# Overlapping the cross-attention output projection and the last FFN down-projection with their post-norms, with residual adds moved to GpSimd

A Trainium2 kernel in raw Bass, reviewed for correctness before it was run.

## The reference

~~~python
import jax, jax.numpy as jnp
from jax import lax
import numpy as np
D_MODEL = 1024
BATCH = 1
SEQ = 1024
DEPTH = 1
N_MEM = 256
ATTN_HEADS = 8
ATTN_KV_HEADS = 2
ATTN_HEAD_DIM = 64
ATTN_WIDTH = ATTN_HEADS * ATTN_HEAD_DIM
ATTN_KV_WIDTH = ATTN_KV_HEADS * ATTN_HEAD_DIM
WINDOW = 128
BLOCK = 128
RET_HEADS = 4
RET_HEAD_DIM = 128
RET_WIDTH = RET_HEADS * RET_HEAD_DIM
RET_CHUNK = 128
MIX_WIDTH = ATTN_WIDTH + RET_WIDTH
IN_COLS = ATTN_WIDTH + 2 * ATTN_KV_WIDTH + 4 * RET_WIDTH
XA_HEADS = 4
XA_HEAD_DIM = D_MODEL // XA_HEADS
D_FF = -(-(8 * D_MODEL) // (3 * 256)) * 256
ROPE_THETA = 10000.0
EPS = 1e-6
kernel_name = "hybrid_swa_retention_memxattn_block"
def rms_norm(x, w):
    xf = x.astype(jnp.float32)
    y = xf * lax.rsqrt(jnp.mean(xf * xf, axis=-1, keepdims=True) + EPS)
    return (y * w.astype(jnp.float32)).astype(x.dtype)
def rope(x):
    S, d = x.shape[1], x.shape[-1]
    inv_freq = ROPE_THETA ** (-jnp.arange(0, d, 2, dtype=jnp.float32) / d)
    ang = jnp.arange(S, dtype=jnp.float32)[:, None] * inv_freq[None, :]
    cos = jnp.cos(ang)[None, :, None, :]
    sin = jnp.sin(ang)[None, :, None, :]
    xf = x.astype(jnp.float32)
    x1, x2 = xf[..., : d // 2], xf[..., d // 2:]
    return jnp.concatenate([x1 * cos - x2 * sin, x1 * sin + x2 * cos], axis=-1).astype(x.dtype)
def window_attention(q, k, v, sink):
    B, S = q.shape[0], q.shape[1]
    nb = S // BLOCK
    G = ATTN_HEADS // ATTN_KV_HEADS
    qb = q.reshape(B, nb, BLOCK, ATTN_KV_HEADS, G, ATTN_HEAD_DIM)
    pad = ((0, 0), (BLOCK, BLOCK), (0, 0), (0, 0))
    kp = jnp.pad(k, pad).reshape(B, nb + 2, BLOCK, ATTN_KV_HEADS, ATTN_HEAD_DIM)
    vp = jnp.pad(v, pad).reshape(B, nb + 2, BLOCK, ATTN_KV_HEADS, ATTN_HEAD_DIM)
    kw = jnp.concatenate([kp[:, :-2], kp[:, 1:-1], kp[:, 2:]], axis=2)
    vw = jnp.concatenate([vp[:, :-2], vp[:, 1:-1], vp[:, 2:]], axis=2)
    s = jnp.einsum('bnqhgd,bnkhd->bhgnqk', qb, kw).astype(jnp.float32) * (ATTN_HEAD_DIM ** -0.5)
    blk = jnp.arange(nb)[:, None, None]
    qpos = blk * BLOCK + jnp.arange(BLOCK)[None, :, None]
    kpos = (blk - 1) * BLOCK + jnp.arange(3 * BLOCK)[None, None, :]
    valid = (jnp.abs(qpos - kpos) <= WINDOW) & (kpos >= 0) & (kpos < S)
    s = jnp.where(valid, s, -jnp.inf)
    sk = sink.astype(jnp.float32).reshape(ATTN_KV_HEADS, G)[None, :, :, None, None, None]
    m = jnp.maximum(jnp.max(s, axis=-1, keepdims=True), sk)
    p = jnp.exp(s - m)
    p = p / (jnp.sum(p, axis=-1, keepdims=True) + jnp.exp(sk - m))
    o = jnp.einsum('bhgnqk,bnkhd->bnqhgd', p.astype(v.dtype), vw)
    return o.reshape(B, S, ATTN_WIDTH)
def retention_scan(q, k, v, log_gamma, strict):
    C = q.shape[3]
    idx = jnp.arange(C, dtype=jnp.float32)
    diff = idx[:, None] - idx[None, :]
    mask = (diff > 0) if strict else (diff >= 0)
    lg = log_gamma[:, None, None]
    dmask = jnp.where(mask[None], jnp.exp(jnp.where(mask[None], diff[None], 0.0) * lg), 0.0)
    s = jnp.einsum('bhncd,bhnmd->bhncm', q, k) * dmask[None, :, None].astype(q.dtype)
    intra = jnp.einsum('bhncm,bhnme->bhnce', s, v)
    k_dec = k * jnp.exp((C - 1 - idx)[None, :] * log_gamma[:, None])[None, :, None, :, None].astype(k.dtype)
    kv = jnp.einsum('bhncd,bhnce->nbhde', k_dec, v)
    chunk_decay = jnp.exp(C * log_gamma).astype(kv.dtype)[None, :, None, None]
    def step(state, kv_n):
        return state * chunk_decay + kv_n, state
    _, prev = lax.scan(step, jnp.zeros_like(kv[0]), kv)
    q_dec = q * jnp.exp((idx + 1)[None, :] * log_gamma[:, None])[None, :, None, :, None].astype(q.dtype)
    inter = jnp.einsum('bhncd,nbhde->bhnce', q_dec, prev)
    return intra + inter
def retention(q, k, v, g, decay_fwd, decay_bwd, gn_w):
    B, S = q.shape[0], q.shape[1]
    N = S // RET_CHUNK
    q = rope(q)
    k = rope(k) * (RET_HEAD_DIM ** -0.5)
    def chunk(t):
        return t.transpose(0, 2, 1, 3).reshape(B, RET_HEADS, N, RET_CHUNK, RET_HEAD_DIM)
    lg_f = jax.nn.log_sigmoid(decay_fwd.astype(jnp.float32))
    lg_b = jax.nn.log_sigmoid(decay_bwd.astype(jnp.float32))
    y_f = retention_scan(chunk(q), chunk(k), chunk(v), lg_f, False).reshape(B, RET_HEADS, S, RET_HEAD_DIM)
    y_b = retention_scan(chunk(q[:, ::-1]), chunk(k[:, ::-1]), chunk(v[:, ::-1]), lg_b, True)
    y_b = y_b.reshape(B, RET_HEADS, S, RET_HEAD_DIM)[:, :, ::-1]
    y = (y_f + y_b).transpose(0, 2, 1, 3).astype(jnp.float32)
    mu = jnp.mean(y, axis=-1, keepdims=True)
    var = jnp.mean(jnp.square(y - mu), axis=-1, keepdims=True)
    yn = ((y - mu) * lax.rsqrt(var + EPS)).reshape(B, S, RET_WIDTH) * gn_w.astype(jnp.float32)
    return (jax.nn.silu(g.astype(jnp.float32)) * yn).astype(g.dtype)
def setup_inputs(seed: int = 0) -> dict:
    key = jax.random.key(seed)
    ks = jax.random.split(key, 24)
    f32 = jnp.float32
    def w(k, shape, fan_in):
        return jax.random.normal(k, shape, f32) * (fan_in ** -0.5)
    def gain(k, n):
        return 1.0 + 0.05 * jax.random.normal(k, (DEPTH, n), f32)
    base = 1.0 - jnp.exp2(-5.0 - jnp.arange(RET_HEADS, dtype=f32))
    base_logit = jnp.log(base / (1.0 - base))
    return {
        "x": jax.random.normal(ks[0], (BATCH, SEQ, D_MODEL), f32),
        "mem": jax.random.normal(ks[1], (BATCH, N_MEM, D_MODEL), f32),
        "norm_mix_pre": gain(ks[2], D_MODEL),
        "norm_mix_post": gain(ks[3], D_MODEL),
        "w_in": w(ks[4], (DEPTH, D_MODEL, IN_COLS), D_MODEL),
        "attn_sink": 0.5 * jax.random.normal(ks[5], (DEPTH, ATTN_HEADS), f32),
        "attn_out_norm": gain(ks[6], ATTN_WIDTH),
        "ret_decay_fwd": base_logit[None] + 0.1 * jax.random.normal(ks[7], (DEPTH, RET_HEADS), f32),
        "ret_decay_bwd": base_logit[None] + 0.1 * jax.random.normal(ks[8], (DEPTH, RET_HEADS), f32),
        "ret_gn": gain(ks[9], RET_WIDTH),
        "w_out": w(ks[10], (DEPTH, MIX_WIDTH, D_MODEL), MIX_WIDTH),
        "norm_xa_pre": gain(ks[11], D_MODEL),
        "norm_xa_post": gain(ks[12], D_MODEL),
        "norm_mem": gain(ks[13], D_MODEL),
        "xa_wq": w(ks[14], (DEPTH, D_MODEL, D_MODEL), D_MODEL),
        "xa_wkv": w(ks[15], (DEPTH, D_MODEL, 2 * D_MODEL), D_MODEL),
        "xa_wo": w(ks[16], (DEPTH, D_MODEL, D_MODEL), D_MODEL),
        "norm_ffn_pre": gain(ks[17], D_MODEL),
        "norm_ffn_post": gain(ks[18], D_MODEL),
        "ffn_w_gu": w(ks[19], (DEPTH, D_MODEL, 2 * D_FF), D_MODEL),
        "ffn_w_down": w(ks[20], (DEPTH, D_FF, D_MODEL), D_FF),
    }
def reference(x, mem, norm_mix_pre, norm_mix_post, w_in, attn_sink, attn_out_norm,
              ret_decay_fwd, ret_decay_bwd, ret_gn, w_out, norm_xa_pre, norm_xa_post,
              norm_mem, xa_wq, xa_wkv, xa_wo, norm_ffn_pre, norm_ffn_post,
              ffn_w_gu, ffn_w_down):
    B, S, _ = x.shape
    M = mem.shape[1]
    o_k = ATTN_WIDTH
    o_v = o_k + ATTN_KV_WIDTH
    o_r = o_v + ATTN_KV_WIDTH
    for l in range(DEPTH):
        h = rms_norm(x, norm_mix_pre[l])
        z = h @ w_in[l]
        aq = z[..., :o_k].reshape(B, S, ATTN_HEADS, ATTN_HEAD_DIM)
        ak = z[..., o_k:o_v].reshape(B, S, ATTN_KV_HEADS, ATTN_HEAD_DIM)
        av = z[..., o_v:o_r].reshape(B, S, ATTN_KV_HEADS, ATTN_HEAD_DIM)
        rq, rk, rv, rg = jnp.split(z[..., o_r:], 4, axis=-1)
        a = window_attention(rope(aq), rope(ak), av, attn_sink[l])
        a = rms_norm(a, attn_out_norm[l])
        r = retention(rq.reshape(B, S, RET_HEADS, RET_HEAD_DIM),
                      rk.reshape(B, S, RET_HEADS, RET_HEAD_DIM),
                      rv.reshape(B, S, RET_HEADS, RET_HEAD_DIM),
                      rg, ret_decay_fwd[l], ret_decay_bwd[l], ret_gn[l])
        mix = jnp.concatenate([a, r], axis=-1) @ w_out[l]
        x = x + rms_norm(mix, norm_mix_post[l])
        h = rms_norm(x, norm_xa_pre[l])
        mn = rms_norm(mem, norm_mem[l])
        q = (h @ xa_wq[l]).reshape(B, S, XA_HEADS, XA_HEAD_DIM)
        kv = (mn @ xa_wkv[l]).reshape(B, M, 2, XA_HEADS, XA_HEAD_DIM)
        s = jnp.einsum('bshd,bmhd->bhsm', q, kv[:, :, 0]).astype(jnp.float32) * (XA_HEAD_DIM ** -0.5)
        p = jax.nn.softmax(s, axis=-1).astype(x.dtype)
        xo = jnp.einsum('bhsm,bmhd->bshd', p, kv[:, :, 1]).reshape(B, S, D_MODEL) @ xa_wo[l]
        x = x + rms_norm(xo, norm_xa_post[l])
        h = rms_norm(x, norm_ffn_pre[l])
        gate, up = jnp.split(h @ ffn_w_gu[l], 2, axis=-1)
        f = (jax.nn.silu(gate) * up) @ ffn_w_down[l]
        x = x + rms_norm(f, norm_ffn_post[l])
    return x
_drawn_inputs = setup_inputs
def setup_inputs(seed=0):
    import zlib
    import numpy as np
    out = dict(_drawn_inputs(seed))
    spreads = {}
    factors = {'attn_sink': 8.0, 'ret_gn': 2.868}
    for name, (base, spread) in spreads.items():
        noise = np.random.default_rng([zlib.crc32(name.encode()), seed]).standard_normal(out[name].shape)
        drawn = base * np.exp(spread * noise) if base else spread * noise
        out[name] = __import__('jax').numpy.asarray(drawn.astype(out[name].dtype))
    for name, factor in factors.items():
        out[name] = (out[name] * factor).astype(out[name].dtype)
    return out
~~~

## The kernel before

This version passed the check below.

Parts that the change does not touch are left out, as marked.

~~~python
from contextlib import ExitStack
import concourse.bass as bass
from concourse import mybir
import numpy as np
F32 = mybir.dt.float32
F32R = mybir.dt.float32r
ALU = mybir.AluOpType
ACT = mybir.ActivationFunctionType
AX = mybir.AxisListType
P = 128
D = 1024
S = 1024
NT = S // P
NK = D // P
N_MEM = 256
NM = N_MEM // P
AH, AKV, AD = 8, 2, 64
G = AH // AKV
RH, RD = 4, 128
XH, XD = 4, 256
DFF = 2816
EPS = 1e-6
MASKED = -1e30
C_Q, C_K, C_V = 0, AH * AD, AH * AD + AKV * AD
C_RQ = C_V + AKV * AD
C_RK, C_RV, C_RG = C_RQ + RH * RD, C_RQ + 2 * RH * RD, C_RQ + 3 * RH * RD
IN_COLS = C_RG + RH * RD
ZP = 8
ZW = IN_COLS // ZP
A_SCALE = AD ** -0.5
R_SCALE = RD ** -0.5
X_SCALE = XD ** -0.5
RING = 4
FG = 256
NG = DFF // FG
U_Z = 0
U_O = U_Z + ZP * NK
U_KV = U_O + 2 * NK
U_Q = U_KV + 4 * NK
U_XO = U_Q + 2 * NK
U_F = U_XO + 2 * NK
U_END = U_F + NG * (NK + 4)
TURNED = dict(x=0, qk=16, c=42, mem=58, h2=62, k=78, h3=82)
ACT_EV = dict(x=0, z=16, qk=80, c=93, o=109, mem=125, h2=129, kv=145, k=153, q=157, xo=173, h3=189, end=205)
DVE_EV = dict(x=0, qk=16, c=29, mem=45, h2=49, h3=65, end=81)
TILES = dict(z=0, o=56, kv=70, q=74, xo=88, f=102)
ROPE_A = 9 * NT
ROPE_R = ROPE_A + 5 * NT
F_EV = DVE_EV["end"] + 4
I_H2, I_H3, I_END = 18, 34, 50
SEQ = [("post", 0)] + [step for t in range(1, NT) for step in (("post", t), ("pre", t - 1))] + [("pre", NT - 1)]
# ... lines 52 to 81 left out
def build(nc, x, mem, norm_mix_pre, norm_mix_post, w_in, attn_sink, attn_out_norm, ret_decay_fwd,
# ... lines 83 to 85 left out
    with ExitStack() as ctx:
        def sb(name, shape, dt=F32):
            return ctx.enter_context(nc.sbuf_tensor(name, shape, dt))
        def sem(name):
            return ctx.enter_context(nc.semaphore(name))
        def overlay(*layouts):
            made = {}
            for n, layout in enumerate(layouts):
                with ExitStack() as inner:
                    use = ctx if n == len(layouts) - 1 else inner
                    for name, shape, dt in layout:
                        made[name] = use.enter_context(nc.sbuf_tensor(name, shape, dt))
# ... lines 98 to 131 left out
        H = overlay(
# ... lines 133 to 141 left out
        Z = overlay(
            [("z", [P, NT, IN_COLS], F32), ("ropet", [P, 2 * NT * (AD // 2 + RD // 2)], F32),
             ("rope_a", [P, D], F32), ("rope_b", [P, D], F32)],
            [("z_1", [P, NT, IN_COLS], F32), ("junk_c", [P, 1536], F32), ("qtab", [P, RH, 2, P], F32),
             ("pTw", [P, G, 3 * P], F32)],
            [("z_2", [P, NT, IN_COLS], F32), ("junk_d", [P, 1536], F32), ("qtab_1", [P, RH, 2, P], F32),
             ("powers", [P, 4 * P], F32)],
            [("x1_1", [P, NT, D], F32), ("y_1", [P, NT, D], F32), ("vM_1", [P, NM, D], F32), ("kM_1", [P, NK, N_MEM], F32),
             ("m_hi", [P, NK, N_MEM], F32R), ("m_lo", [P, NK, N_MEM], F32R), ("mem_t", [P, NM, D], F32)],
            [("x1_2", [P, NT, D], F32), ("y_2", [P, NT, D], F32), ("vM_2", [P, NM, D], F32), ("kM_2", [P, NK, N_MEM], F32),
             ("pTx", [P, NM, XH, 512], F32), ("px", [P, 2, XH, N_MEM], F32)],
            [("x1_3", [P, NT, D], F32), ("qX", [P, NK, S], F32)],
            [("x1_4", [P, NT, D], F32), ("y_4", [P, NT, D], F32), ("f_hi", [P, 2, 2, S], F32R),
             ("f_lo", [P, 2, 2, S], F32R), ("gs", [P, 4, 512], F32)],
            [("x1", [P, NT, D], F32), ("y", [P, NT, D], F32), ("vM", [P, NM, D], F32), ("kM", [P, NK, N_MEM], F32),
             ("free_1", [P, 4096], F32), ("junk", [P, D], F32), ("free_2", [P, D], F32)],
        )
        z, ropet, rope_a, rope_b, junk_c, qtab, pTw, powers = (
            Z[n] for n in ("z", "ropet", "rope_a", "rope_b", "junk_c", "qtab", "pTw", "powers"))
        m_hi, m_lo, mem_t, pTx, px, qX, f_hi, f_lo, gs, x1, y, vM, kM, junk = (
            Z[n] for n in ("m_hi", "m_lo", "mem_t", "pTx", "px", "qX", "f_hi", "f_lo", "gs", "x1", "y", "vM", "kM", "junk"))
        kst = mem_t
        na, nr = NT * AD // 2, NT * RD // 2
        rt = ropet[:, :]
        cos_a = rt[:, 0:na].rearrange("p (t d) -> p t d", t=NT)
        sin_a = rt[:, na:2 * na].rearrange("p (t d) -> p t d", t=NT)
        cos_r = rt[:, 2 * na:2 * na + nr].rearrange("p (t d) -> p t d", t=NT)
        sin_r = rt[:, 2 * na + nr:2 * na + 2 * nr].rearrange("p (t d) -> p t d", t=NT)
        ps = ctx.enter_context(nc.psum_tensor("ps", [P, 8, 512], F32))
        w_loaded = [sem(f"w_loaded{i}") for i in range(RING)]
        w_rounded = sem("w_rounded")
        w_split = sem("w_split")
        w_used = sem("w_used")
        tile_done = sem("tile_done")
# ... lines 176 to 244 left out
        out_v = out[0].rearrange("(t p) d -> t p d", p=P)
        def rows(v, lo=0, hi=None):
            return v[0:1, :].partition_broadcast(P) if hi is None else v[0:1, lo:hi].partition_broadcast(P)
        def bank(b, n=512):
            return ps[:, b, 0:n]
        def qk_dst(i):
# ... lines 251 to 259 left out
        def _(sp):
            def load(u, k, dst, src, first=False):
                if not first:
                    sp.wait_ge(w_split, u + (k - RING + 1))
                sp.dma_start(dst, src).then_inc(w_loaded[k % RING], 16)
            def piece(u, view, cols, width, first=False):
                for k in range(NK):
                    load(u, k, raw[:, k % RING, 0:width], view[k, :, cols], first and k < RING)
# ... lines 268 to 278 left out
            def gate_up(u, g):
                for k in range(NK):
                    load(u, k, raw[:, k % RING, :].rearrange("p (two f) -> p two f", two=2),
                         wgu_v[k, :, :, bass.ds(g * FG, FG)])
            def down(u, g):
                for c in range(2):
                    for kk in range(2):
# ... lines 286 to 288 left out
                u = i * 24 + (U_F + NK)
                gate_up(u, i * 2 + 1)
                down(u + 8, i * 2)
                gate_up(u + 12, i * 2 + 2)
                down(u + 20, i * 2 + 1)
            down(U_END - 4, NG - 1)
            for t in range(NT):
                sp.wait_ge(added, 2 * NT + t + 1)
                sp.dma_start(out_v[t], x1[:, t, :]).then_inc(stored, 16)
            sp.wait_ge(stored, 16 * NT)
        @block.gpsimd
        def _(pool):
            def split(u, u0, k, width, first=False, loads=None):
                s = k % RING
                n = 16 * ((u0 + k) // RING + 1)
                pool.wait_ge(w_loaded[s], n if loads is None else loads * 16 + n)
                if not first:
                    pool.wait_ge(w_used, u + (k - RING + 1))
                nc.gpsimd.tensor_tensor(w_hi[:, s, 0:width], raw[:, s, 0:width],
                                        zero[:, 0:1].broadcast_to([P, width]), ALU.add).then_inc(w_rounded, 1)
                pool.wait_ge(w_rounded, u + (k + 1))
                nc.gpsimd.tensor_tensor(w_lo[:, s, 0:width], raw[:, s, 0:width], w_hi[:, s, 0:width].bitcast(F32),
                                        ALU.subtract).then_inc(w_split, 1)
            pool.wait_ge(set_up, 1)
            for k in range(NK):
                split(U_Z, U_Z, k, ZW, k < RING)
            with pool.Fori(1, ZP) as c:
                for k in range(NK):
                    split(c * NK + U_Z, U_Z, k, ZW, loads=c * 2)
            pool.wait_ge(gb_in, 32)
            for t in range(NT):
                pool.wait_ge(gate_on, t + 1)
                g = z[:, t, C_RG:C_RG + RH * RD]
                nc.gpsimd.tensor_tensor(g, g, gain_b[:, 512:1024], ALU.mult).then_inc(gated, 1)
            pool.wait_ge(dk_v, 12)
            pool.wait_ge(sc_ready, NT * AH)
            for h in range(RH):
                if h:
                    pool.wait_ge(r_y, NT * h)
                for f in range(2):
                    nc.gpsimd.tensor_tensor(qdec[:, f, :, :], rqT[:, h, :].rearrange("p (n i) -> p n i", n=NT),
                                            qtab[:, h, f, :].unsqueeze(1).broadcast_to([P, NT, P]),
                                            ALU.mult).then_inc(r_qd, 1)
            for base, pieces in ((U_O, 2), (U_KV, 4), (U_Q, 2), (U_XO, 2)):
                with pool.Fori(0, pieces) as c:
                    for k in range(NK):
                        split(c * NK + base, base, k, 512, loads=c * 2)
            for k in range(NK):
                split(U_F, U_F, k, 512)
                if k == RING - 1:
                    pool.wait_ge(turned, TURNED["h3"] + 2 * NT)
                    for t in range(NT):
                        nc.gpsimd.memset(y[:, t, :], 0.0).then_inc(y_zero, 1)
            with pool.Fori(0, NG // 2) as i:
                for k in range(24):
                    split(i * 24 + (U_F + NK), U_F + NK, k, 512, loads=i * 6)
            for k in range(4):
                split(U_END - 4, U_END - 4, k, 512)
        @block.tensor
        def _(pe):
            def transpose_to(b, col, src):
                return nc.tensor.transpose(ps[:, b, col:col + P], src, ident[:, :])
            def three(out, a_hi, a_lo, b_hi, b_lo, start, stop):
                nc.tensor.matmul(out, a_hi, b_hi, start=start, stop=False)
                nc.tensor.matmul(out, a_hi, b_lo, start=False, stop=False)
                return nc.tensor.matmul(out, a_lo, b_hi, start=False, stop=stop)
            def product(u, nbanks, width, bank_free, operands, b0=0, nk=NK, done=tile_done):
                for k in range(nk):
                    pe.wait_ge(w_split, u + (k + 1))
                    for t in range(nbanks):
                        if k == 0:
                            bank_free(t)
                        last = three(ps[:, b0 + t, 0:width], *operands(k, t), k == 0, k == nk - 1)
                        if t == nbanks - 1:
                            last.then_inc(w_used, 1)
                        elif k == nk - 1:
                            last.then_inc(done, 1)
            def rows_by_weights(hi, lo, width):
                def operands(k, t):
                    s = k % RING
                    return (hi[:, k, t * P:(t + 1) * P], lo[:, k, t * P:(t + 1) * P],
                            w_hi[:, s, 0:width], w_lo[:, s, 0:width])
                return operands
            def turn_rows(t, srcs, b, ready, free):
                ready()
                for half in range(2):
                    free(half)
                    for j in range(4):
                        last = transpose_to(b + half, j * P, srcs(4 * half + j))
                    last.then_inc(turned, 1)
            pe.wait_ge(c_in, 16 * 5)
            for t in range(NT):
                turn_rows(t, lambda j: z[:, t, j * P:(j + 1) * P], 2 * (t % 4),
                          lambda: pe.wait_ge(scaled, t + 1),
                          lambda half: pe.wait_ge(dve_ev, 2 * (t - 4) + half + 1) if t >= 4 else None)
            pe.wait_ge(dve_ev, DVE_EV["qk"])
            with pe.Fori(0, ZP) as c:
                product(c * NK + U_Z, NT, ZW,
                        lambda t: pe.wait_ge(act_ev, c * NT + (ACT_EV["z"] - NT + t + 1)),
                        rows_by_weights(t_hi, t_lo, ZW))
            groups = [(lambda t, j=j: z[:, t, C_Q + j * P:C_Q + (j + 1) * P], ROPE_A)
                      for j in range(G)]
            groups += [(lambda t: z[:, t, C_K:C_V], ROPE_A)]
            groups += [(lambda t, o=C_RQ + h * RD: z[:, t, o:o + RD], ROPE_R) for h in range(2 * RH)]
            pe.wait_ge(act_ev, ACT_EV["qk"])
            for i in range(2 * len(groups)):
                src, steps = groups[i // 2]
                pe.wait_ge(roped, steps)
                if i >= 8:
                    if i % 2 == 0:
                        pe.wait_ge(act_ev, ACT_EV["qk"] + (i - 8) // 2 + 1)
                    else:
                        pe.wait_ge(dve_ev, DVE_EV["qk"] + (i - 8) // 2 + 1)
                for j in range(4):
                    last = transpose_to(i % 8, j * P, src(4 * (i % 2) + j))
                last.then_inc(turned, 1)
            pe.wait_ge(act_ev, ACT_EV["c"])
            pe.wait_ge(dve_ev, DVE_EV["c"])
            def keys(n):
                return max(n - 1, 0), min(n + 2, NT)
# ... lines 409 to 416 left out
            def copied(q):
                s, j = divmod(q, G)
                pe.wait_ge(w_pd if j % 2 else w_pa, 2 * s + j // 2 + 1)
            def turn_probs(s, j):
                n, g = divmod(s, AKV)
# ... lines 422 to 426 left out
                for kb in range(k1 - k0):
                    last = transpose_to(4 + q % 3, kb * P, sm[:, s % 2, j, kb * P:(kb + 1) * P])
                last.then_inc(w_tr, 1)
            def values(s, j):
                n, g = divmod(s, AKV)
# ... lines 432 to 515 left out
            for c in range(4):
# ... lines 517 to 519 left out
                turn_tile("h2", 2 * NT + NM, 2 * c + 1)
            pe.wait_ge(act_ev, kv_seen(3, 1))
            for i in range(4):
                for j in range(4):
                    kt, mt = divmod(4 * i + j, NM)
                    last = transpose_to(i, j * P, kst[:, mt, kt * P:(kt + 1) * P])
                last.then_inc(turned, 1)
            pe.wait_ge(dve_ev, DVE_EV["h3"])
            pe.wait_ge(act_ev, ACT_EV["q"])
            def features_by_rows(k, t):
                s, m, half = k % RING, t // 2, t % 2
                return (w_hi[:, s, m * P:(m + 1) * P], w_lo[:, s, m * P:(m + 1) * P],
                        t_hi[:, k, half * 512:(half + 1) * 512], t_lo[:, k, half * 512:(half + 1) * 512])
            with pe.Fori(0, 2) as c:
                product(c * NK + U_Q, NT, 512,
                        lambda t: pe.wait_ge(act_ev, c * NT + (ACT_EV["q"] - NT + t + 1)),
                        features_by_rows)
            pe.wait_ge(act_ev, ACT_EV["xo"])
            def mem_scores(t):
                if t >= 2:
                    pe.wait_ge(x_exp, XH * (t - 1))
                for h in range(XH):
                    o = ps[:, 2 * (t % 2) + h // 2, (h % 2) * N_MEM:(h % 2 + 1) * N_MEM]
                    for kk in range(2):
                        last = nc.tensor.matmul(o, qX[:, 2 * h + kk, t * P:(t + 1) * P], kM[:, 2 * h + kk, :],
                                                start=kk == 0, stop=kk == 1)
                last.then_inc(x_sc, 1)
            def mem_turn(t):
                pe.wait_ge(x_nrm, 2 * t + 2)
                for b in range(2):
                    if t:
                        pe.wait_ge(x_pd if b else x_pa, t)
                    for j in range(4):
                        h, mm = 2 * b + j // 2, j % 2
                        last = transpose_to(4 + b, j * P, px[:, t % 2, h, mm * P:(mm + 1) * P])
                    last.then_inc(x_tr, 1)
            def mem_values(half):
                pe.wait_ge(x_pa, 4 * (half + 1))
                pe.wait_ge(x_pd, 4 * (half + 1))
                for d in range(NK):
# ... lines 560 to 562 left out
                    for mm in range(NM):
                        last = nc.tensor.matmul(ps[:, 6 + d % 2, :], vM[:, mm, d * P:(d + 1) * P], pTx[:, mm, d // 2, :],
                                                start=mm == 0, stop=mm == NM - 1)
                    last.then_inc(x_pv, 1)
            mem_scores(0)
            for t in range(NT):
                if t + 1 < NT:
                    mem_scores(t + 1)
                mem_turn(t)
                if t % 4 == 3:
                    mem_values(t // 4)
            pe.wait_ge(x_lo, 2 * NK)
            pe.wait_ge(x_exp, XH * NT)
            with pe.Fori(0, 2) as c:
                product(c * NK + U_XO, NT, 512,
                        lambda t: pe.wait_ge(act_ev, c * NT + (ACT_EV["xo"] - NT + t + 1)),
                        rows_by_weights(t_hi, t_lo, 512))
            pe.wait_ge(act_ev, ACT_EV["h3"])
            for t in range(NT):
                turn_tile("h3", 3 * NT + NM, t)
            pe.wait_ge(dve_ev, DVE_EV["end"])
            def gate_up(u, seen=None):
                def operands(k, t):
                    s, ch, half, up = k % RING, t // 4, t // 2 % 2, t % 2
                    w = slice(up * FG + ch * P, up * FG + (ch + 1) * P)
                    return (w_hi[:, s, w], w_lo[:, s, w],
                            t_hi[:, k, half * 512:(half + 1) * 512], t_lo[:, k, half * 512:(half + 1) * 512])
                product(u, 8, 512, lambda t: None if seen is None else pe.wait_ge(dve_ev, seen + (t + 1)), operands)
            def down(u, buf, low, free):
                pe.wait_ge(f_low, low)
                for c in range(2):
                    def operands(k, t):
                        s = 2 * c + k
                        return (f_hi[:, buf, k, t * P:(t + 1) * P], f_lo[:, buf, k, t * P:(t + 1) * P],
                                w_hi[:, s, :], w_lo[:, s, :])
                    product(u + 2 * c, NT, 512, lambda t: pe.wait_ge(dve_ev, free(c, t)), operands, nk=2, done=f_bank)
            gate_up(U_F)
            pe.wait_ge(dve_ev, F_EV)
            with pe.Fori(0, NG // 2) as i:
                for odd in range(2):
                    u = i * 24 + (U_F + NK + 12 * odd)
                    start = i * 40 + (F_EV + 20 * odd)
                    gate_up(u, start - 8)
                    down(u + NK, odd, i * 8 + 4 * (odd + 1),
                         lambda c, t: start + ((t // 2 + 1) if c == 0 else (4 + t + 1)))
            last_start = F_EV + 20 * (NG - 1)
            down(U_END - 4, (NG - 1) % 2, 4 * NG, lambda c, t: last_start + 8 * (c - 1) + t + 1)
        @block.scalar
        def _(act):
            def square_root(i, src, scratch, n, ready):
                ready()
                nc.scalar.activation(scratch, src, ACT.Square, accum_out=ss[:, i:i + 1]).then_inc(summed, 1)
                act.wait_ge(summed, i + 1)
                nc.scalar.activation(rms[:, i:i + 1], ss[:, i:i + 1], ACT.Sqrt, bias=eps[:, 0:1],
                                     scale=1.0 / n).then_inc(rooted, 1)
            def hi_parts(n, dst, col):
                for half in range(2):
                    act.wait_ge(turned, n + half + 1)
                    b = turn_bank(n + half)
                    nc.scalar.activation(dst[:, 4 * half:4 * half + 4, col:col + P],
                                         bank(b).rearrange("p (k i) -> p k i", k=4), ACT.Copy).then_inc(act_ev, 1)
            def tile_ready(stage, c, t, nbanks, u):
                if t < nbanks - 1:
                    act.wait_ge(tile_done, c * (nbanks - 1) + (TILES[stage] + t + 1))
                else:
                    act.wait_ge(w_used, u + NK)
            for t in range(NT):
                act.dma_start(z[:, t, 0:D], x_v[t]).then_inc(x_in[t], 16)
# ... lines 631 to 647 left out
            with act.Fori(0, ZP) as c:
                for t in range(NT):
                    tile_ready("z", c, t, NT, c * NK + U_Z)
                    nc.scalar.activation(z[:, t, bass.ds(c * ZW, ZW)], bank(t, ZW), ACT.Copy).then_inc(act_ev, 1)
            act.wait_ge(scaled, NT)
            act.dma_start(gain_a[:, :], rows(norm_mix_post)).then_inc(ga_in, 16)
            act.wait_ge(act_ev, ACT_EV["qk"])
            for t in range(NT):
                g = z[:, t, C_RG:C_RG + RH * RD]
# ... lines 657 to 659 left out
            for i in range(0, 26, 2):
                act.wait_ge(turned, TURNED["qk"] + i + 1)
                nc.scalar.activation(qk_dst(i), bank(i % 8), ACT.Copy).then_inc(act_ev, 1)
            act.wait_ge(c_in, 16 * 5)
            nc.scalar.activation(dec_t[:, 0, :], dec[:, :], ACT.Abs).then_inc(dk_a, 1)
# ... lines 665 to 751 left out
            def sums(seq, i0, items, scratch, added0):
                for i in items:
# ... lines 754 to 756 left out
                    else:
                        square_root(i0 + i, x1[:, t, :], scratch, D, lambda: act.wait_ge(added, added0 + t + 1))
            scratch = kM[:, 0:4, :].rearrange("p a b -> p (a b)")
            act.wait_ge(act_ev, ACT_EV["h2"])
            done = 0
            def until(t, i0, scr, added0):
                nonlocal done
                end = SEQ.index(("pre", min(t, NT - 1))) + 1
# ... lines 765 to 767 left out
            for c in range(4):
                for t in range(NM):
                    if t == 0:
                        act.wait_ge(tile_done, TILES["kv"] + c + 1)
                    else:
                        act.wait_ge(w_used, U_KV + NK * (c + 1))
                    dst = kst if c < 2 else vM
                    nc.scalar.activation(dst[:, t, (c % 2) * 512:(c % 2 + 1) * 512], bank(2 * (c % 2) + t),
                                         ACT.Copy).then_inc(act_ev, 1)
                for t in (2 * c, 2 * c + 1):
                    hi_parts(TURNED["h2"] + 2 * t, t_hi, t * P)
                    until(t + 2, I_H2, scratch, 0)
            for i in range(4):
                act.wait_ge(turned, TURNED["k"] + i + 1)
                nc.scalar.activation(kM[:, 2 * i:2 * i + 2, :], bank(i).rearrange("p (k m) -> p k m", k=2),
                                     ACT.Copy).then_inc(act_ev, 1)
            act.wait_ge(added, NT)
            act.dma_start(gain_a[:, :], rows(norm_xa_post)).then_inc(ga_in, 16)
            act.wait_ge(scaled, 3 * NT + NM)
# ... lines 787 to 797 left out
            for t in range(NT):
                if t + 1 < NT:
                    mem_exp(t + 1)
                act.wait_ge(x_tr, 2 * t + 1)
                if t >= 4:
                    act.wait_ge(x_pv, NK)
                nc.scalar.activation(pTx[:, :, 0:2, (t % 4) * P:(t % 4 + 1) * P],
                                     bank(4).rearrange("p (h m i) -> p m h i", h=2, m=2), ACT.Copy).then_inc(x_pa, 1)
                if t % 4 == 3:
                    half = t // 4
                    for d in range(NK):
                        act.wait_ge(x_pv, NK * half + d + 1)
                        nc.scalar.activation(t_hi[:, d, half * 512:(half + 1) * 512], bank(6 + d % 2),
                                             ACT.Copy).then_inc(x_hi, 1)
            product_out("xo", U_XO, lambda c, t: y[:, t, bass.ts(c, 512)])
            act.wait_ge(act_ev, ACT_EV["h3"])
            done = 0
            until(1, I_H3, junk[:, :], NT)
            for t in range(NT):
                hi_parts(TURNED["h3"] + 2 * t, t_hi, t * P)
                until(t + 2, I_H3, junk[:, :], NT)
            act.wait_ge(added, 2 * NT)
            act.dma_start(gain_a[:, :], rows(norm_ffn_post)).then_inc(ga_in, 16)
            def group(g, seen, first=False):
                def silu(p):
                    act.wait_ge(tile_done, g * 7 + (TILES["f"] + 2 * p + 1))
                    if not first:
                        act.wait_ge(f_low, g * 4 + (p - 3))
                    nc.scalar.activation(gs[:, p, :], bank(2 * p), ACT.Silu).then_inc(f_silu, 1)
                def high(p):
                    act.wait_ge(dve_ev, seen + (p + 1))
                    nc.scalar.activation(f_hi[:, buf, p // 2, (p % 2) * 512:(p % 2 + 1) * 512], gs[:, p, :],
                                         ACT.Copy).then_inc(f_high, 1)
                silu(0)
                silu(1)
                high(0)
                silu(2)
                high(1)
                silu(3)
                high(2)
                high(3)
            buf = 0
            group(0, DVE_EV["end"], True)
            with act.Fori(0, NG // 2) as i:
                for buf in (1, 0):
                    group(i * 2 + (2 - buf), i * 40 + (F_EV + 20 * (1 - buf)))
            for t in range(NT):
                square_root(I_END + t, y[:, t, :], junk[:, :], D,
                            lambda: act.wait_ge(dve_ev, F_EV + 20 * (NG - 1) + NT + t + 1))
        @block.vector
        def _(dve):
            def invert(i):
                dve.wait_ge(rooted, i + 1)
                nc.vector.reciprocal(rstd[:, i:i + 1], rms[:, i:i + 1]).then_inc(inverted, 1)
                dve.wait_ge(inverted, i + 1)
            def lo_parts(hi_count, n, hi, lo, col):
                for half in range(2):
                    dve.wait_ge(act_ev, hi_count + half + 1)
                    b = turn_bank(n + half)
                    nc.vector.tensor_tensor(lo[:, 4 * half:4 * half + 4, col:col + P],
                                            bank(b).rearrange("p (k i) -> p k i", k=4),
                                            hi[:, 4 * half:4 * half + 4, col:col + P].bitcast(F32),
                                            ALU.subtract).then_inc(dve_ev, 1)
            nc.vector.memset(zero[:, :], 0.0).then_inc(set_up, 1)
            nc.vector.memset(eps[:, :], EPS).then_inc(set_up, 1)
# ... lines 863 to 873 left out
            for c0, c1, d, cos, sin, pieces in ((C_Q, C_V, AD, cos_a, sin_a, 2), (C_RQ, C_RV, RD, cos_r, sin_r, 6)):
# ... lines 875 to 877 left out
                for t in range(NT):
                    dve.wait_ge(act_ev, ACT_EV["z"] + NT * (pieces - 1) + t + 1)
                    if n:
                        dve.wait_ge(roped, n)
# ... lines 882 to 893 left out
                    for h0, h1, o in outs:
                        nc.vector.tensor_tensor(o[:, :, 0, :], a[:, h0:h1, 0, :], b[:, h0:h1, 0, :],
                                                ALU.subtract).then_inc(roped, 1)
                        nc.vector.tensor_tensor(o[:, :, 1, :], a[:, h0:h1, 1, :], b[:, h0:h1, 1, :],
                                                ALU.add).then_inc(roped, 1)
                    n += 3 + 2 * len(outs)
            for i in range(1, 26, 2):
                dve.wait_ge(turned, TURNED["qk"] + i + 1)
                nc.vector.tensor_copy(qk_dst(i), bank(i % 8)).then_inc(dve_ev, 1)
            dve.wait_ge(c_in, 16 * 5)
            nc.vector.tensor_scalar(nsink[:, :], sink[:, :], -1.0, None, ALU.mult).then_inc(w_den, 1)
# ... lines 905 to 1031 left out
            for m in range(NM):
                lo_parts(ACT_EV["mem"] + 2 * m, TURNED["mem"] + 2 * m, m_hi, m_lo, m * P)
            def norm_steps(i0, items, added0, fresh):
                for i in items:
                    kind, t = SEQ[i]
                    invert(i0 + i)
                    r = rstd[:, i0 + i:i0 + i + 1]
                    if kind == "post":
                        after_product(t, r, added0, fresh)
                    else:
                        nc.vector.scalar_tensor_tensor(out=y[:, t, :], in0=x1[:, t, :], scalar=r, in1=gain_b[:, :],
                                                       op0=ALU.mult, op1=ALU.mult).then_inc(scaled, 1)
            posts = 0
            def after_product(t, r, added0, fresh):
                nonlocal posts
                posts += 1
                nc.vector.scalar_tensor_tensor(out=y[:, t, :], in0=y[:, t, :], scalar=r, in1=gain_a[:, :],
                                               op0=ALU.mult, op1=ALU.mult).then_inc(r_post, 1)
                dve.wait_ge(r_post, posts)
                if fresh:
                    dve.wait_ge(x1_in[t], 16)
                nc.vector.tensor_tensor(x1[:, t, :], x1[:, t, :], y[:, t, :], ALU.add).then_inc(added, 1)
            def norm_stage(i0, stage, added0, fresh):
                done = 0
                for t in range(-1, NT):
                    if t >= 0:
                        base = H2_HI(t) if stage == "h2" else ACT_EV["h3"] + 2 * t
                        lo_parts(base, TURNED[stage] + 2 * t, t_hi, t_lo, t * P)
                    end = SEQ.index(("pre", min(t + 2, NT - 1))) + 1
                    norm_steps(i0, range(done, end), added0, fresh)
                    done = max(done, end)
            dve.wait_ge(ga_in, 32)
            dve.wait_ge(gb_in, 64)
            norm_stage(I_H2, "h2", 0, True)
            def mem_max(t):
                dve.wait_ge(x_sc, t + 1)
                b = 2 * (t % 2)
                nc.vector.tensor_reduce(wmx[:, t, 0:XH],
                                        ps[:, b:b + 2, :].rearrange("p b (h m) -> p (b h) m", h=2), AX.X,
                                        ALU.max).then_inc(x_mx, 1)
                dve.wait_ge(x_mx, 2 * t + 1)
                nc.vector.tensor_scalar(wnm[:, t, 0:XH], wmx[:, t, 0:XH], -X_SCALE, None, ALU.mult).then_inc(x_mx, 1)
            mem_max(0)
            for t in range(NT):
# ... lines 1076 to 1086 left out
                nc.vector.tensor_copy(pTx[:, :, 2:4, (t % 4) * P:(t % 4 + 1) * P],
                                      bank(5).rearrange("p (h m i) -> p m h i", h=2, m=2)).then_inc(x_pd, 1)
                if t % 4 == 3:
                    half = t // 4
# ... lines 1091 to 1098 left out
            def group(g, u):
                def prod(p):
                    dve.wait_ge(f_silu, g * 4 + (p + 1))
                    if p < 3:
                        dve.wait_ge(tile_done, g * 7 + (TILES["f"] + 2 * p + 2))
                    else:
                        dve.wait_ge(w_used, u + NK)
                    nc.vector.tensor_tensor(gs[:, p, :], gs[:, p, :], bank(2 * p + 1), ALU.mult).then_inc(dve_ev, 1)
                def low(p):
                    dve.wait_ge(f_high, g * 4 + (p + 1))
                    c = slice((p % 2) * 512, (p % 2 + 1) * 512)
                    nc.vector.tensor_tensor(f_lo[:, buf, p // 2, c], gs[:, p, :], f_hi[:, buf, p // 2, c].bitcast(F32),
                                            ALU.subtract).then_inc(f_low, 1)
                prod(0)
                prod(1)
# ... lines 1114 to 1118 left out
                low(3)
            def accumulate(d, u, before):
                for c in range(2):
                    for t in range(NT):
                        if t < NT - 1:
                            dve.wait_ge(f_bank, d * 14 + (7 * c + t + 1))
                        else:
                            dve.wait_ge(w_used, u + (2 * c + 2))
                        if c == 0 and t == 0:
                            dve.wait_ge(dve_ev, before)
                        v = y[:, t, c * 512:(c + 1) * 512]
                        nc.vector.tensor_tensor(v, bank(t), v, ALU.add).then_inc(dve_ev, 1)
            buf = 0
            dve.wait_ge(y_zero, NT)
            group(0, U_F)
            with dve.Fori(0, NG // 2) as i:
                for odd in range(2):
                    buf = 1 - odd
                    u = i * 24 + (U_F + NK + 12 * odd)
                    group(i * 2 + (1 + odd), u)
                    accumulate(i * 2 + odd, u + NK, i * 40 + (F_EV + 20 * odd))
            accumulate(NG - 1, U_END - 4, F_EV + 20 * (NG - 1))
            dve.wait_ge(ga_in, 64)
            dve.wait_ge(dve_ev, F_EV + 20 * (NG - 1) + 2 * NT)
            for t in range(NT):
                invert(I_END + t)
                after_product(t, rstd[:, I_END + t:I_END + t + 1], 0, False)
_INS = ["x", "mem", "norm_mix_pre", "norm_mix_post", "w_in", "attn_sink", "attn_out_norm", "ret_decay_fwd",
        "ret_decay_bwd", "ret_gn", "w_out", "norm_xa_pre", "norm_xa_post", "norm_mem", "xa_wq", "xa_wkv", "xa_wo",
        "norm_ffn_pre", "norm_ffn_post", "ffn_w_gu", "ffn_w_down"]
_OUTS = [((1, S, D), "float32")]
def kernel(**inputs):
    import numpy as _np
    import concourse.bacc as _bacc
    from concourse import mybir as _mybir
    from concourse.bass_utils import run_bass_kernel_spmd as _run
    nc = _bacc.Bacc("TRN2", target_bir_lowering=False, num_devices=1)
    arrays, args = {}, []
    for name in _INS:
# ... lines 1158 to 1160 left out
    for name, a in arrays.items():
        args.append(nc.dram_tensor(name, a.shape, _mybir.dt.from_np(a.dtype), kind="ExternalInput").ap())
    for i, (shape, dtype) in enumerate(_OUTS):
        dt = _mybir.dt.from_np(_np.dtype(dtype))
        args.append(nc.dram_tensor(f"out_{i}_dram", shape, dt, kind="ExternalOutput").ap())
# ... lines 1166 to 1169 left out
~~~

## The change

The change shortens two tails: the second half of the cross-attention output projection and the final FFN down-projection. Both are reordered row tile by row tile, so that a tile's norm can start while TensorE still works on later tiles. To allow this for the projection, four of its eight weight blocks are kept in a second pair of buffers laid over the dead `vM` and `kM`, so all eight are resident at once. The residual adds of these two stages move from VectorE to GpSimd, which is told by `r_post` that a row is ready.

~~~diff
--- before.py
+++ after.py
@@ -150,8 +150,10 @@
              ("m_hi", [P, NK, N_MEM], F32R), ("m_lo", [P, NK, N_MEM], F32R), ("mem_t", [P, NM, D], F32)],
             [("x1_2", [P, NT, D], F32), ("y_2", [P, NT, D], F32), ("vM_2", [P, NM, D], F32), ("kM_2", [P, NK, N_MEM], F32),
              ("pTx", [P, NM, XH, 512], F32), ("px", [P, 2, XH, N_MEM], F32)],
             [("x1_3", [P, NT, D], F32), ("qX", [P, NK, S], F32)],
+            [("x1_5", [P, NT, D], F32), ("y_5", [P, NT, D], F32), ("w_hi2", [P, RING, 512], F32R),
+             ("w_lo2", [P, RING, 512], F32R)],
             [("x1_4", [P, NT, D], F32), ("y_4", [P, NT, D], F32), ("f_hi", [P, 2, 2, S], F32R),
              ("f_lo", [P, 2, 2, S], F32R), ("gs", [P, 4, 512], F32)],
             [("x1", [P, NT, D], F32), ("y", [P, NT, D], F32), ("vM", [P, NM, D], F32), ("kM", [P, NK, N_MEM], F32),
              ("free_1", [P, 4096], F32), ("junk", [P, D], F32), ("free_2", [P, D], F32)],
@@ -159,8 +161,9 @@
         z, ropet, rope_a, rope_b, junk_c, qtab, pTw, powers = (
             Z[n] for n in ("z", "ropet", "rope_a", "rope_b", "junk_c", "qtab", "pTw", "powers"))
         m_hi, m_lo, mem_t, pTx, px, qX, f_hi, f_lo, gs, x1, y, vM, kM, junk = (
             Z[n] for n in ("m_hi", "m_lo", "mem_t", "pTx", "px", "qX", "f_hi", "f_lo", "gs", "x1", "y", "vM", "kM", "junk"))
+        w_hi2, w_lo2 = Z["w_hi2"], Z["w_lo2"]
         kst = mem_t
         na, nr = NT * AD // 2, NT * RD // 2
         rt = ropet[:, :]
         cos_a = rt[:, 0:na].rearrange("p (t d) -> p t d", t=NT)
@@ -297,18 +300,19 @@
                 sp.dma_start(out_v[t], x1[:, t, :]).then_inc(stored, 16)
             sp.wait_ge(stored, 16 * NT)
         @block.gpsimd
         def _(pool):
-            def split(u, u0, k, width, first=False, loads=None):
+            def split(u, u0, k, width, first=False, loads=None, hi=w_hi, lo=w_lo, used=None):
                 s = k % RING
+                w_used_up = u + (k - RING + 1) if used is None else used
                 n = 16 * ((u0 + k) // RING + 1)
                 pool.wait_ge(w_loaded[s], n if loads is None else loads * 16 + n)
                 if not first:
-                    pool.wait_ge(w_used, u + (k - RING + 1))
-                nc.gpsimd.tensor_tensor(w_hi[:, s, 0:width], raw[:, s, 0:width],
+                    pool.wait_ge(w_used, w_used_up)
+                nc.gpsimd.tensor_tensor(hi[:, s, 0:width], raw[:, s, 0:width],
                                         zero[:, 0:1].broadcast_to([P, width]), ALU.add).then_inc(w_rounded, 1)
                 pool.wait_ge(w_rounded, u + (k + 1))
-                nc.gpsimd.tensor_tensor(w_lo[:, s, 0:width], raw[:, s, 0:width], w_hi[:, s, 0:width].bitcast(F32),
+                nc.gpsimd.tensor_tensor(lo[:, s, 0:width], raw[:, s, 0:width], hi[:, s, 0:width].bitcast(F32),
                                         ALU.subtract).then_inc(w_split, 1)
             pool.wait_ge(set_up, 1)
             for k in range(NK):
                 split(U_Z, U_Z, k, ZW, k < RING)
@@ -328,12 +332,24 @@
                 for f in range(2):
                     nc.gpsimd.tensor_tensor(qdec[:, f, :, :], rqT[:, h, :].rearrange("p (n i) -> p n i", n=NT),
                                             qtab[:, h, f, :].unsqueeze(1).broadcast_to([P, NT, P]),
                                             ALU.mult).then_inc(r_qd, 1)
-            for base, pieces in ((U_O, 2), (U_KV, 4), (U_Q, 2), (U_XO, 2)):
+            for base, pieces in ((U_O, 2), (U_KV, 4), (U_Q, 2)):
                 with pool.Fori(0, pieces) as c:
                     for k in range(NK):
                         split(c * NK + base, base, k, 512, loads=c * 2)
+            for k in range(NK):
+                split(U_XO, U_XO, k, 512)
+            u = U_XO + NK
+            for k in range(RING):
+                split(u, u, k, 512, hi=w_hi2, lo=w_lo2, used=U_XO + RING)
+            for k in range(RING, NK):
+                split(u, u, k, 512, used=U_XO + k + 1)
+            def add_rows(n0):
+                for t in range(NT):
+                    pool.wait_ge(r_post, n0 + t + 1)
+                    nc.gpsimd.tensor_tensor(x1[:, t, :], x1[:, t, :], y[:, t, :], ALU.add).then_inc(added, 1)
+            add_rows(NT)
             for k in range(NK):
                 split(U_F, U_F, k, 512)
                 if k == RING - 1:
                     pool.wait_ge(turned, TURNED["h3"] + 2 * NT)
@@ -343,8 +359,9 @@
                 for k in range(24):
                     split(i * 24 + (U_F + NK), U_F + NK, k, 512, loads=i * 6)
             for k in range(4):
                 split(U_END - 4, U_END - 4, k, 512)
+            add_rows(2 * NT)
         @block.tensor
         def _(pe):
             def transpose_to(b, col, src):
                 return nc.tensor.transpose(ps[:, b, col:col + P], src, ident[:, :])
@@ -368,8 +385,21 @@
                     s = k % RING
                     return (hi[:, k, t * P:(t + 1) * P], lo[:, k, t * P:(t + 1) * P],
                             w_hi[:, s, 0:width], w_lo[:, s, 0:width])
                 return operands
+            def last_piece(u, seen, hi2, lo2):
+                for t in range(NT):
+                    pe.wait_ge(act_ev, seen + t + 1)
+                    for k in range(NK):
+                        if t == 0:
+                            pe.wait_ge(w_split, u + k + 1)
+                        hi, lo = (hi2, lo2) if k < RING else (w_hi, w_lo)
+                        last = three(ps[:, t, :], t_hi[:, k, t * P:(t + 1) * P], t_lo[:, k, t * P:(t + 1) * P],
+                                     hi[:, k % RING, :], lo[:, k % RING, :], k == 0, k == NK - 1)
+                        if t == NT - 1:
+                            last.then_inc(w_used, 1)
+                        elif k == NK - 1:
+                            last.then_inc(tile_done, 1)
             def turn_rows(t, srcs, b, ready, free):
                 ready()
                 for half in range(2):
                     free(half)
@@ -572,12 +602,11 @@
                 if t % 4 == 3:
                     mem_values(t // 4)
             pe.wait_ge(x_lo, 2 * NK)
             pe.wait_ge(x_exp, XH * NT)
-            with pe.Fori(0, 2) as c:
-                product(c * NK + U_XO, NT, 512,
-                        lambda t: pe.wait_ge(act_ev, c * NT + (ACT_EV["xo"] - NT + t + 1)),
-                        rows_by_weights(t_hi, t_lo, 512))
+            product(U_XO, NT, 512, lambda t: pe.wait_ge(act_ev, ACT_EV["xo"] - NT + t + 1),
+                    rows_by_weights(t_hi, t_lo, 512))
+            last_piece(U_XO + NK, ACT_EV["xo"], w_hi2, w_lo2)
             pe.wait_ge(act_ev, ACT_EV["h3"])
             for t in range(NT):
                 turn_tile("h3", 3 * NT + NM, t)
             pe.wait_ge(dve_ev, DVE_EV["end"])
@@ -604,10 +633,19 @@
                     start = i * 40 + (F_EV + 20 * odd)
                     gate_up(u, start - 8)
                     down(u + NK, odd, i * 8 + 4 * (odd + 1),
                          lambda c, t: start + ((t // 2 + 1) if c == 0 else (4 + t + 1)))
-            last_start = F_EV + 20 * (NG - 1)
-            down(U_END - 4, (NG - 1) % 2, 4 * NG, lambda c, t: last_start + 8 * (c - 1) + t + 1)
+            pe.wait_ge(f_low, 4 * NG)
+            for n in range(2 * NT):
+                t, c = divmod(n, 2)
+                pe.wait_ge(dve_ev, F_EV + 20 * (NG - 1) + n - 8 + 1)
+                for k in range(2):
+                    s = 2 * c + k
+                    if t == 0:
+                        pe.wait_ge(w_split, U_END - 4 + s + 1)
+                    last = three(ps[:, n % 8, :], f_hi[:, (NG - 1) % 2, k, t * P:(t + 1) * P],
+                                 f_lo[:, (NG - 1) % 2, k, t * P:(t + 1) * P], w_hi[:, s, :], w_lo[:, s, :], k == 0, k == 1)
+                last.then_inc(f_bank, 1)
         @block.scalar
         def _(act):
             def square_root(i, src, scratch, n, ready):
                 ready()
@@ -808,15 +846,27 @@
                     for d in range(NK):
                         act.wait_ge(x_pv, NK * half + d + 1)
                         nc.scalar.activation(t_hi[:, d, half * 512:(half + 1) * 512], bank(6 + d % 2),
                                              ACT.Copy).then_inc(x_hi, 1)
-            product_out("xo", U_XO, lambda c, t: y[:, t, bass.ts(c, 512)])
-            act.wait_ge(act_ev, ACT_EV["h3"])
-            done = 0
-            until(1, I_H3, junk[:, :], NT)
+            def last_piece_out(stage, i0, scr, added0):
+                nonlocal done
+                u0 = {"xo": U_XO}[stage]
+                for t in range(NT):
+                    tile_ready(stage, 0, t, NT, u0)
+                    nc.scalar.activation(y[:, t, 0:512], bank(t), ACT.Copy).then_inc(act_ev, 1)
+                done = 0
+                for t in range(NT):
+                    tile_ready(stage, 1, t, NT, u0 + NK)
+                    nc.scalar.activation(y[:, t, 512:1024], bank(t), ACT.Copy).then_inc(act_ev, 1)
+                    act.wait_ge(act_ev, ACT_EV[stage] + NT + t + 1)
+                    end = SEQ.index(("pre", t - 1)) + 1 if t else 1
+                    sums(SEQ, i0, range(done, end), scr, added0)
+                    done = end
+            last_piece_out("xo", I_H3, junk[:, :], NT)
             for t in range(NT):
                 hi_parts(TURNED["h3"] + 2 * t, t_hi, t * P)
-                until(t + 2, I_H3, junk[:, :], NT)
+                if t == 0:
+                    until(NT - 1, I_H3, junk[:, :], NT)
             act.wait_ge(added, 2 * NT)
             act.dma_start(gain_a[:, :], rows(norm_ffn_post)).then_inc(ga_in, 16)
             def group(g, seen, first=False):
                 def silu(p):
@@ -842,9 +892,9 @@
                 for buf in (1, 0):
                     group(i * 2 + (2 - buf), i * 40 + (F_EV + 20 * (1 - buf)))
             for t in range(NT):
                 square_root(I_END + t, y[:, t, :], junk[:, :], D,
-                            lambda: act.wait_ge(dve_ev, F_EV + 20 * (NG - 1) + NT + t + 1))
+                            lambda: act.wait_ge(dve_ev, F_EV + 20 * (NG - 1) + 2 * t + 2))
         @block.vector
         def _(dve):
             def invert(i):
                 dve.wait_ge(rooted, i + 1)
@@ -1046,19 +1096,20 @@
                 nonlocal posts
                 posts += 1
                 nc.vector.scalar_tensor_tensor(out=y[:, t, :], in0=y[:, t, :], scalar=r, in1=gain_a[:, :],
                                                op0=ALU.mult, op1=ALU.mult).then_inc(r_post, 1)
-                dve.wait_ge(r_post, posts)
                 if fresh:
+                    dve.wait_ge(r_post, posts)
                     dve.wait_ge(x1_in[t], 16)
-                nc.vector.tensor_tensor(x1[:, t, :], x1[:, t, :], y[:, t, :], ALU.add).then_inc(added, 1)
+                    nc.vector.tensor_tensor(x1[:, t, :], x1[:, t, :], y[:, t, :], ALU.add).then_inc(added, 1)
             def norm_stage(i0, stage, added0, fresh):
                 done = 0
                 for t in range(-1, NT):
                     if t >= 0:
                         base = H2_HI(t) if stage == "h2" else ACT_EV["h3"] + 2 * t
                         lo_parts(base, TURNED[stage] + 2 * t, t_hi, t_lo, t * P)
-                    end = SEQ.index(("pre", min(t + 2, NT - 1))) + 1
+                    ahead = t + 2 if stage == "h2" else NT + t - 1
+                    end = SEQ.index(("pre", min(ahead, NT - 1))) + 1
                     norm_steps(i0, range(done, end), added0, fresh)
                     done = max(done, end)
             dve.wait_ge(ga_in, 32)
             dve.wait_ge(gb_in, 64)
@@ -1136,14 +1187,21 @@
                     buf = 1 - odd
                     u = i * 24 + (U_F + NK + 12 * odd)
                     group(i * 2 + (1 + odd), u)
                     accumulate(i * 2 + odd, u + NK, i * 40 + (F_EV + 20 * odd))
-            accumulate(NG - 1, U_END - 4, F_EV + 20 * (NG - 1))
+            last = F_EV + 20 * (NG - 1)
             dve.wait_ge(ga_in, 64)
-            dve.wait_ge(dve_ev, F_EV + 20 * (NG - 1) + 2 * NT)
-            for t in range(NT):
-                invert(I_END + t)
-                after_product(t, rstd[:, I_END + t:I_END + t + 1], 0, False)
+            for t in range(NT + 2):
+                if t < NT:
+                    for c in range(2):
+                        dve.wait_ge(f_bank, (NG - 1) * 14 + 2 * t + c + 1)
+                        dve.wait_ge(dve_ev, last)
+                        v = y[:, t, c * 512:(c + 1) * 512]
+                        nc.vector.tensor_tensor(v, bank((2 * t + c) % 8), v, ALU.add).then_inc(dve_ev, 1)
+                if t >= 2:
+                    invert(I_END + t - 2)
+                    dve.wait_ge(dve_ev, last + 2 * (t - 2) + 2)
+                    after_product(t - 2, rstd[:, I_END + t - 2:I_END + t - 1], 0, False)
 _INS = ["x", "mem", "norm_mix_pre", "norm_mix_post", "w_in", "attn_sink", "attn_out_norm", "ret_decay_fwd",
         "ret_decay_bwd", "ret_gn", "w_out", "norm_xa_pre", "norm_xa_post", "norm_mem", "xa_wq", "xa_wkv", "xa_wo",
         "norm_ffn_pre", "norm_ffn_post", "ffn_w_gu", "ffn_w_down"]
 _OUTS = [((1, S, D), "float32")]
~~~

## The check

The check is the build for the chip, then a run in the instruction-level simulator with its race detector on. The run must end, and the outputs must be finite and agree with the reference within bounds. The ways it can end:

A. it passes
B. a data race: two accesses to the same memory (SBUF, PSUM or DRAM) that nothing orders, a PSUM bank conflict among them
C. a semaphore race: a wait that different increments can meet, or an increment or clear that is not ordered with a wait and can change what the wait sees
D. deadlock or hang: instructions wait on each other for ever, whether the build finds the cycle, the simulator stops, or the run times out
E. NaN or inf turns up in an output or on the way
F. wrong values: finite, but they differ from the reference by more than the check allows
G. a read of memory that was never written or still holds another tile's data, or an access out of bounds
H. the build refuses the kernel: no space, an operand or instruction that the hardware rules do not allow, or a check of the builder such as low-precision accumulation
I. the chip stops the program with an error

## The review, before the run

**Second weight buffers.** `w_hi2` and `w_lo2` start after `x1` and `y`, so they occupy floats 16384–20480, exactly `vM` and `kM`.
- The first four late splits wait for `used=U_XO + RING`. PE reaches that count only after `pe.wait_ge(x_lo, 2 * NK)` and `pe.wait_ge(x_exp, XH * NT)`, so every `mem_values` and `mem_scores` read is over.
- `qX` ends at 16384 and `pTx` begins at 20480, so neither is touched.
- `f_hi` reuses the range later, behind PE's gate/up product.
- The layout is 20480 floats against 26624 for the last one, so space is unchanged. Both tensors are F32R and are written by the same rounding ops as `w_hi` and `w_lo`.

**Ring slots.** Late unit k=4..7 goes to slot k-4 and waits for `U_XO + k + 1`, the last use of that slot.
- `last_piece` increments `w_used` eight times at t=7. With U_XO=128 and U_F=144, the next `split(U_F, …, k)` waits for 141+k, the end of late unit 4+k, which held that slot.
- `w_split` and `w_rounded` still advance once per unit, so SP's waits hold.

**Projection banks and counts.** PE waits for `act_ev` ≥ 173+t+1 before rewriting bank t, which is its first-half eviction.
- `tile_done` goes 88→95→102, and ACT asks for 96+t in the second half. The last tile uses `w_used` ≥ 144.
- Before Square, ACT waits for its own `act_ev` at 181+t+1, so both halves of the row are written. `junk` lies over `px`, whose readers are finished.

**Norm order, h3.** ACT's `sums` covers post0; post1, pre0; … post7, pre6. It then runs `hi_parts(0)`, pre7 and the rest.
- VectorE runs through pre6 (`ahead`=6), then `lo_parts(0)`, pre7 and the rest. The orders match.
- pre t needs GpSimd's add of row t, which needs only post t. GpSimd reaches `add_rows(NT)` once the first half of the product is consumed. There is no cycle.

**Residual adds.** This is the place that deserves the least trust, because the wait on `r_post` left VectorE for rows that are not fresh.
- GpSimd waits for `r_post` ≥ n0+t+1, adds, and increments `added`. ACT's pre Square waits for `added`, and VectorE's pre write of `y` waits for `rooted`. The overwrite of `y[:, t, :]` therefore follows GpSimd's read.
- `added` now has two producers. VectorE's eight h2 increments reach the first GpSimd increment through ACT's pre sums, `rooted` and `r_post`, so the two sets are ordered.
- The `gain_a` reload waits for `added` ≥ 16, which implies all h3 posts have read it.
- The memset of `y` waits for all h3 transposes.
- The final GpSimd read of `x1` follows its earlier write through ACT, VectorE and `r_post`.

**Last down-projection.** `F_EV`=85, so `last`=285.
- For n<8, PE waits for 278+n, which is exactly when bank n's previous accumulation ends. For n≥8 the same formula means item n-8 has been read. By the Trainium skill's PSUM page, overlapping PE and VectorE access to one bank and quadrant is an error; these waits exclude it.
- `f_bank` starts at 10·14=140, and VectorE waits for 140+2t+c+1, matching one increment per item.
- Weight waits at t=0 cover all four slots. The missing final `w_used` increments have no waiter.
- ACT waits for 285+2t+2, both halves of row t. VectorE posts row t-2 after `rooted`. GpSimd adds it and SP stores on `added` ≥ 17+t.
- ACT's `junk` over `gs` is safe because PE waited for `f_low` ≥ 44 before the `f_bank` values that feed those `dve_ev` counts.

**Numerics and flags.** Each bank still accumulates over k in the same order, with start on the first matmul and stop on the last. Python scoping holds: `done` has an enclosing binding.

**Remaining doubt.** Unshown lines (`sums`' post branch, `turn_bank`, `until`) are not edited, and their contracts appear preserved.

Chances: A 86, B 5, C 2, D 3, E 1, F 1, G 1, H 1, I 0.
Forecast: A

## The result

The version passed the check.

## Which parts matter

Each of these was run through the same check:

- the change without its part at lines 372 to 609 (from `def turn_rows(t, srcs, b, ready, free):`) of the kernel before: failed with a data race ("RaceCondition: Single-core race (core 0) / READ(w_hi) without proper synchronization with prior op WRITE(w_hi) which is Pool instruction #302, but this READ is only synchronized with Pool instructions through #295. / Prior Instruction I-1136 :  PL TensorTensor wait:S[w_used]>=133 out=[dt.float32r@w_hi_set:[[2048, 128], [1, 512]]] in=[dt.float32@raw_set:[[2048, 128], [1, 512]], dt.float32@zero_set:[[1, 128], [0, 512]]] op=AluOpType.add  update:S[w_rounded]++1")
- the change without its part at lines 812 to 846 (from `product_out("xo", U_XO, lambda c, t: y[:, t, bass.ts(c, 512)])`) of the kernel before: deadlocked ("DeadlockException: Deadlock detected! / simulate(): machine quiescent with 48 timeline(s) still parked — deadlock: /   core 0 I-1165: parked on SemWait { wait: SyncWait { sync_type: semaphore, id: 165, ant_name: Some("r_post"), wait_mode: sem_ge_imm, wait_value: Some(14), wait_reg: None }, receive_overhead_ns: 35 }")
- the change without its part at lines 1050 to 1145 (from `dve.wait_ge(r_post, posts)`) of the kernel before: failed with a data race ("RaceCondition: Single-core race (core 0) / READ(x1) without proper synchronization with prior op WRITE(x1) which is DVE instruction #713, but this READ is only synchronized with DVE instructions through #712. / Prior Instruction I-8246 : DVE TensorTensor wait:S[r_post]>=9 out=[dt.float32@x1_set:[[8192, 128], [1, 1024]]] in=[dt.float32@x1_set:[[8192, 128], [1, 1024]], dt.float32@y_set:[[8192, 128], [1, 1024]]] op=AluOpType.add  update:S[added]++1")

## Why

The full version passed. Three runs, each with one engine's part left out, show how tightly the parts depend on each other.

**Weight blocks (TensorE part).** With `U_XO` = 128, late unit k = 4 is the only split that waits for `w_used` ≥ 133 (`used=U_XO + k + 1`). It overwrites slot 0 of `w_hi`.
- In the passing version, `last_piece` reads units 0 to 3 from `w_hi2` and `w_lo2` (`(hi2, lo2) if k < RING else (w_hi, w_lo)`). It touches `w_hi` slot 0 only for unit 4, after `w_split` ≥ 141.
- Without this part, the old loop's second trip reads `w_hi` slot 0 for unit 0 after `w_split` ≥ 137.
- The tool reports that read as ordered only through Pool #295, against a write at #302. The count agrees: if #295 is unit 0's subtract, units 1 to 3 take #296–#301, and #302 is unit 4's add.

**Norm order (ScalarE part).** VectorE now runs all posts, and pres through row 6, before `lo_parts` of tile 0 (`ahead` is `NT + t - 1`, which is 6 at t = -1). `last_piece_out` supplies the matching square roots before any `hi_parts`; only pre 7 is left for `until(NT - 1, …)`.

Without this part the run deadlocks, with a wait for `r_post` ≥ 14. That is row 5 in `add_rows(NT)`.
- On VectorE, post 5 stands before `lo_parts` of tile 0.
- On the old ScalarE order, `hi_parts` of tile 2 stands before `until(4, …)`, which holds post 5's square root.
- So Pool waits for VectorE's post 5, VectorE for ScalarE's root, and ScalarE for the turn of tile 2.
- That turn must in turn wait for `lo_parts` of tile 0. This last link fits turning with four banks, but `turn_tile` and `turn_bank` are left out, so it is inferred from the value 14.

The same part holds the final wait, `F_EV + 20 * (NG - 1) + 2 * t + 2`. The old value for row 0 is `last` + 9. VectorE has made 6 increments when it first inverts, so the old value would hang there as well (not run alone).

**Residual add (VectorE part).** Left out, VectorE still adds into `x1` while GpSimd adds too. The tool names VectorE's add, waiting for `r_post` ≥ 9 (row 0 of h3), and a read ordered only through the instruction before it. The report does not name the reader; GpSimd's row-0 add, which also waits for `r_post` ≥ 9, fits.

In the passing version only `fresh` rows are added on VectorE. For the h3 rows the chain is `r_post` → GpSimd add → `added` → ScalarE's Square → `rooted`, and only then does VectorE overwrite `y`. For the final rows the chain ends at `added`, which SP's store waits for.

**Last down-projection.** `F_EV` = 85, so `last` = 285.
- TensorE waits for 278 + n. For n < 8 that is the end of bank n's previous accumulation; for later n it is the read of item n - 8.
- `f_bank` enters at 140 and rises once per item, which is what `(NG - 1) * 14 + 2 * t + c + 1` expects.
- An offset one lower in TensorE's wait would let it restart a bank that VectorE may still read (not run).

**Not settled.** No run left out the GpSimd part or the layout. The final TensorE loop was left out only together with the weight-block edits, in the run that stopped at the race on `w_hi`, so it was not tested by itself. The deadlock does not show which of its hunk's edits would suffice alone. Nothing shown measures whether the change is faster.

## On a chip

No chip run is shown, so agreement on silicon and any gain in speed stay open. The Trainium skill's SBUF page says a VectorE instruction with two SBUF inputs contends with a GpSimd instruction that reads SBUF, the later one blocking; moving the adds to GpSimd may therefore save less than expected, and the simulated check says nothing of that.

## The review in hindsight

The forecast was right. The deciding step was the walk through both engines' norm orders: VectorE "runs through pre6 (`ahead`=6), then `lo_parts(0)`" set against ScalarE's sequence, ending in "The orders match." The run without the ScalarE part shows that the kernel hangs when this match is broken. The slot count for late units 4 to 7 and the walk through the residual adds also covered the places where the other two runs raced.

One step was thinner than it should have been. For the tail the review wrote "ACT waits for 285+2t+2, both halves of row t", which shows that the data is ready but not that VectorE reaches that count before it blocks on `rooted`. The number that closes it is in the code: at t = 2 VectorE has made 6 increments, so 291 stands against the 287 that row 0 needs.

## What to carry to other kernels

When one engine's order of steps is changed, write out the order on every engine that feeds it, and check that no engine blocks on an item that its supplier issues only after waiting, directly or through other engines, for a later step of that same engine; here the new VectorE order with the old ScalarE order deadlocked. When a ring gains a second set of buffers, check which set each consumer reads for each unit, since a producer freed by earlier counts will overwrite the old slots. When work moves to another engine, make sure the old engine no longer does it: the run in which VectorE and GpSimd both still added into `x1` ended in a race on `x1`.
